# A change to a kernel

A Trainium2 kernel in raw Bass. Each change is traced through the code before it is run; then its result is given, and at the end why.

## The inputs

From the reference program:

~~~python
D_MODEL = 1024
BATCH = 1
SEQ = 256
DEPTH = 2
BRANCH_WIDTH = 512
N_BRANCHES = 3
SWA_Q_HEADS = 8
SWA_KV_HEADS = 2
SWA_GROUP = SWA_Q_HEADS // SWA_KV_HEADS
SWA_HEAD_DIM = BRANCH_WIDTH // SWA_Q_HEADS
WINDOW = 128
N_BUCKETS = 32
MAX_DISTANCE = 128
CONV_CHANNELS = BRANCH_WIDTH
CONV_WIDTH = 31
MLA_HEADS = 8
MLA_Q_RANK = 256
MLA_KV_RANK = 128
MLA_NOPE_DIM = 64
MLA_ROPE_DIM = 32
MLA_V_DIM = BRANCH_WIDTH // MLA_HEADS
ROPE_THETA = 10000.0
Q_BLOCK = 128
D_FF = 4 * D_MODEL
EPS = 1e-6
NEG_INF = -1e30
IN_SPLIT_SIZES = (
    SWA_Q_HEADS * SWA_HEAD_DIM,
    SWA_KV_HEADS * SWA_HEAD_DIM,
    SWA_KV_HEADS * SWA_HEAD_DIM,
    2 * CONV_CHANNELS,
    MLA_Q_RANK,
    MLA_KV_RANK,
    MLA_ROPE_DIM,
    N_BRANCHES * D_MODEL,
)
IN_COLS = sum(IN_SPLIT_SIZES)
IN_SPLIT_POINTS = tuple(sum(IN_SPLIT_SIZES[: i + 1]) for i in range(len(IN_SPLIT_SIZES) - 1))
DEPTH_2 = 1
GRID_W = 64
CTX_LEN = 256
H_RET = 4
RET_DK = 128
RET_DV = 128
RET_W = H_RET * RET_DV
def setup_inputs(seed=0):
    out = dict(first_inputs(seed))
    for name, value in second_inputs(seed + 1).items():
        if name != "x":
            out[name + "_2"] = value
    return out
def setup_inputs(seed=0):
    import zlib
    import numpy as np
    out = dict(_drawn_inputs(seed))
    spreads = {}
    factors = {'swa_sinks': 5.902,
     'g_q_norm': 4.025,
     'g_kv_norm': 3.303,
     'b_conv_ln': 3.579,
     'norm_mix_post_2': 4.203,
     'norm_ffn_post_2': 6.246,
     'gdn_a_log_2': 2.812,
     'ret_gn_w_2': 4.008,
     'gdn_norm_w_2': 4.677}
    for name, (base, spread) in spreads.items():
        noise = np.random.default_rng([zlib.crc32(name.encode()), seed]).standard_normal(out[name].shape)
        drawn = base * np.exp(spread * noise) if base else spread * noise
        out[name] = jnp.asarray(drawn.astype(out[name].dtype))
    for name, factor in factors.items():
        out[name] = (out[name] * factor).astype(out[name].dtype)
    return out
~~~

## The kernel

This version passes the check below. Parts that the changes do not touch are left out, as marked.

~~~python
from contextlib import ExitStack
import numpy as np
import concourse.bass as bass
import concourse.mybir as mybir
ALU = mybir.AluOpType
ACT = mybir.ActivationFunctionType
AX = mybir.AxisListType
F32 = mybir.dt.float32
I32 = mybir.dt.int32
F32R = mybir.dt.float32r
P = 128
D = 1024
T = 256
KT = D // P
LAYERS = 2
# ... lines 16 to 22 left out
CHUNK = 4096
SLOTS = 4
# ... lines 25 to 92 left out
def tables():
# ... lines 94 to 114 left out
    for n in range(7):
        b = 1 << n
        pair = (i[:, None] // (2 * b)) == (i[None, :] // (2 * b))
# ... lines 118 to 127 left out
    put("cos2", np.cos(ang).astype(np.float32).reshape(2, P, 64).transpose(1, 0, 2).reshape(P, 128))
    put("sin2", np.sin(ang).astype(np.float32).reshape(2, P, 64).transpose(1, 0, 2).reshape(P, 128))
# ... lines 130 to 138 stand in the diff
def at(l, per_layer, n):
    return l * per_layer + n
def build(nc, stream, experts, params_once, params_layer, consts, positions, ctx_t, x_t, small, wt_rows, out):
    with ExitStack() as ctx:
        def sb(name, shape, dt=F32):
            return ctx.enter_context(nc.sbuf_tensor(name, shape, dt))
        def sem(name):
            return ctx.enter_context(nc.semaphore(name))
# ... lines 147 to 150 left out
        def placed(name, at_, dims, dt=F32R):
            return nc.alloc_sbuf_tensor_at(name, [P, *dims], dt, offset=mem_at + 4 * at_)
# ... lines 153 to 159 left out
        def carve(at_, *dims):
            n = int(np.prod(dims))
            v = arena[:, at_:at_ + n]
            if len(dims) == 1:
                return v
# ... lines 165 to 171 stand in the diff
        ckvT = carve(10240, 2, T)
        csq = carve(24568, 3, T)
# ... lines 174 to 176 left out
        yT = carve(15872, 12, T)
# ... lines 178 to 185 left out
        hx = carve(26112, KT, T)
        sq_in = carve(26112, KT, T)
        ARENA_AT = SLOTS * CHUNK
        slot_raw = [placed(f"slot_{n}", CHUNK * n, [CHUNK], F32) for n in range(SLOTS)]
        slot_lo = [placed(f"slot_{n}_rest", CHUNK * n, [CHUNK]) for n in range(SLOTS)]
        w_hi = placed("weights_rounded", ARENA_AT + 16384, [3, CHUNK // 2])
        hm_hi = placed("h_mlp_rounded", ARENA_AT + 26112, [KT, T])
        hm_lo = placed("h_mlp_rest", ARENA_AT + 23552, [KT, T])
        ff_hi = placed("ff_rounded", ARENA_AT, [FF_TILES, T])
# ... lines 195 to 200 stand in the diff
        bias = sb("bias", [P, HEADS, 384])
        rope_at = -(-nc.sbuf_base // 32) * 32
# ... lines 203 to 229 left out
        landed = [sem(f"chunk_landed_{s}") for s in range(SLOTS)]
        used = [sem(f"chunk_used_{s}") for s in range(SLOTS)]
        full = [sem(f"bank_full_{b}") for b in range(2)]
        free = [sem(f"bank_free_{b}") for b in range(2)]
# ... lines 234 to 244 left out
        s_bs = sem("bias_rows_stored")
# ... lines 246 to 249 left out
        s_h = sem("h_ready")
# ... lines 251 to 255 left out
        s_rot = sem("rotary_done")
# ... lines 257 to 263 left out
        s_pv = sem("heads_done")
        s_y = sem("y_copied")
# ... lines 266 to 268 left out
        s_yc = sem("y_conv_ready")
        s_mg = sem("merged_ready")
        s_st = sem("sums_of_squares_full")
        s_hd = sem("hidden_ready")
        s_hh = sem("hidden_rounded")
# ... lines 274 to 279 stand in the diff
            def __init__(self, eng, s):
# ... lines 281 to 288 left out
        def bank_of(name):
            return PAIR_AT[name] % 2
        def pair(name):
            return ps[:, bank_of(name), :].rearrange("p (h t) -> p h t", h=2)
        def wait_free(eng, name, l):
            eng.wait_ge(free[bank_of(name)], at(l, BANK_PAIRS, PAIR_AT[name] // 2 + 1))
        def wait_read(eng, name, l):
            eng.wait_ge(free[bank_of(name)], at(l, BANK_PAIRS, PAIR_AT[name] // 2 + 2))
        def wait_full(eng, name, l):
            eng.wait_ge(full[bank_of(name)], at(l, BANK_PAIRS, PAIR_AT[name] // 2 + 1))
        def wait_chunk(pe, l, c):
            pe.wait_ge(landed[c % SLOTS], at(l, 16 * LAYER_CHUNKS // SLOTS, 16 * (c // SLOTS + 1)))
# ... lines 301 to 305 left out
        ORDER = [LAYER_AT + c for c in range(LAYERS * LAYER_CHUNKS)]
# ... lines 307 to 311 left out
        far = carve(10752, 2 * C // 8, 2 * C)
# ... lines 313 to 319 stand in the diff
                pe.wait_ge(s_reach, 2 if i < 2 else 3)
                m = near if i < 2 else far
                m = m.rearrange("p q k -> p (q k)")
                for j in range(QG):
                    o = (QG * (i if i < 2 else i - 2) + j) * 512
                    mm = nc.tensor.matmul(ps[N_BUCKETS * j:N_BUCKETS * (j + 1), 2 + i, :], bias_w[:, :], m[:, o:o + 512], start=True, stop=True)
                mm.then_inc(s_bf, 1)
        def copy_bias_tile(act, i):
            act.wait_ge(s_bf, i + 1)
            nc.scalar.copy(bias_tile(i), ps[:, 2 + i, :]).then_inc(s_bc, 1)
        def store_bias(sp):
            sp.wait_ge(s_bc, 6)
            rows = bias_rows.rearrange("(q g) h k -> q (g h) k", g=QG)
            for j in range(QG):
                for i in range(6):
                    src = bias_tile(i)[N_BUCKETS * j:N_BUCKETS * (j + 1), :]
                    if i < 2:
                        q0 = 4 * (QG * i + j)
                        dst = rows[q0:q0 + 4, :, 0:128].rearrange("q g k -> g q k")
                        sp.dma_start(dst, src.rearrange("p (q k) -> p q k", q=4)).then_inc(s_bs, 16)
                    else:
                        q0 = 2 * (QG * (i - 2) + j)
                        dst = rows[q0:q0 + 2, :, 128:384].rearrange("q g k -> g q k")
                        sp.dma_start(dst, src.rearrange("p (q k) -> p q k", q=2)).then_inc(s_bs, 16)
        def load_bias(sp):
            sp.wait_ge(s_bs, 16 * 6 * QG)
# ... lines 346 to 560 left out
        def second_tensor(pe):
# ... lines 562 to 564 left out
            def mul(o, lhs, rhs, start, stop, **kw):
                mm = nc.tensor.matmul(o, lhs, rhs, start=start, stop=stop, **kw)
                if pend and start and not stop:
                    mm.then_inc(used[pend.pop()], 1)
                return mm
            def take():
                c = chunk_at[0]
                chunk_at[0] += 1
                pe.wait_ge(landed[c % SLOTS], 16 * (c // SLOTS + 1))
                return slot_raw[c % SLOTS][:, :]
            def spent():
                assert not pend
                pend.append((chunk_at[0] - 1) % SLOTS)
            def done(mm, name):
                mm.then_inc(full2[b2(name)], 1)
# ... lines 580 to 991 left out
        def second_scalar(act):
# ... lines 993 to 1193 left out
            for i in range(4):
                got(act, f"wo{i}")
                A(sq_post[:, 2 * i:2 * i + 2, :], bank2(f"wo{i}", 2), ACT.Square, scale=0.5).then_inc(E_("squares"), 1)
# ... lines 1197 to 1209 left out
        def experts_scalar(act, link):
            A = nc.scalar.activation
            act.wait_ge(E_("tables_full"), 1)
            A(rw[:, 0, :, :], ps[:, 2, 0:P].rearrange("p (t e) -> p t e", t=2), ACT.Exp, scale=-1.0).then_inc(E_("router_exp"), 1)
            for i in range(4):
                act.wait_ge(E_("turned"), i + 1)
                nc.scalar.copy(h2_hi[i // 2][:, 512 * (i % 2):512 * (i % 2) + 512], ps[:, 4 + i, :]).then_inc(E_("h2_rounded"), 1)
# ... lines 1217 to 1221 left out
            def copy_hidden(dst, bank, n):
                act.wait_ge(E_("hidden_turned"), n)
                nc.scalar.copy(dst, ps[:, bank, 0:256].rearrange("p (k s) -> p k s", k=2)).then_inc(E_("hidden_copied"), 1)
            for t in range(2):
                copy_hidden(hidT[:, t, :, :], t, t + 1)
            def copy_gathered(g, i):
                act.wait_ge(E_("gathered"), 4 * g + i + 1)
                nc.scalar.copy(xg[g % 2][:, 2 * i:2 * i + 2, :], ps[:, 1, :].rearrange("p (k s) -> p k s", k=2)).then_inc(E_("gathered_copied"), 1)
            for i in range(4):
                copy_gathered(0, i)
            for i in range(UNITS):
# ... lines 1233 to 1241 left out
                for half in range(2):
# ... lines 1243 to 1245 left out
                    nc.scalar.copy(y_hi[:, 512 * half:512 * half + 512], ps[:, 2 + half, :]).then_inc(E_("y_by_scalar"), 1)
# ... lines 1247 to 1255 left out
            for half in range(2):
                A(y_norm[:, 0, 512 * half:512 * half + 512], ps[:, 4 + half, :], ACT.Identity, scale=y_scale[:, 0:1]).then_inc(E_("y_by_scalar"), 1)
# ... lines 1258 to 1260 left out
        def sync_tail(sp):
            for s in range(SLOTS):
                sp.wait_ge(used[s], NCHUNK // SLOTS + 1)
# ... lines 1264 to 1293 left out
        def second_vector(dve):
            link = Step(dve, E_("vector_step_2"))
            tt, ts, stt = nc.vector.tensor_tensor, nc.vector.tensor_scalar, nc.vector.scalar_tensor_tensor
# ... lines 1297 to 1423 left out
            for n, (q, s, d) in enumerate(RET_STEPS):
# ... lines 1425 to 1435 left out
                dst = r_prev[d][d if q == 0 else 1 - d]
# ... lines 1437 to 1670 left out
            for i in range(4):
                dve.wait_ge(E_("h2_rounded"), i + 1)
                o = slice(512 * (i % 2), 512 * (i % 2) + 512)
                tt(h2_lo[i // 2][:, o], ps[:, 4 + i, :], h2_hi[i // 2][:, o].bitcast(F32), ALU.subtract).then_inc(E_("h2_rest"), 1)
# ... lines 1675 to 1707 left out
            def hidden(dst, src, bank, weight, n):
                dve.wait_ge(E_("silu_done"), n)
                if weight is None:
                    tt(dst, src, ps[:, bank, 256:512], ALU.mult).then_inc(E_("expert_hidden_ready"), 1)
                else:
                    stt(dst, src, weight, ps[:, bank, 256:512], ALU.mult, ALU.mult).then_inc(E_("expert_hidden_ready"), 1)
# ... lines 1714 to 1778 left out
            for i in range(UNITS):
# ... lines 1780 to 1786 left out
                for half in range(2):
                    dve.wait_ge(E_("y_by_scalar"), 2 * i + half + 1)
                    o = slice(512 * half, 512 * half + 512)
                    tt(y_lo[:, o], ps[:, 2 + half, :], y_hi[:, o].bitcast(F32), ALU.subtract).then_inc(E_("y_by_vector"), 1)
# ... lines 1791 to 1805 left out
        def _(sp):
# ... lines 1807 to 1811 left out
            for i, chunk in enumerate(ORDER):
                sp.wait_ge(used[i % SLOTS], i // SLOTS + 1)
                sp.dma_start(slot_raw[i % SLOTS][:, :], stream[chunk]).then_inc(landed[i % SLOTS], 16)
# ... lines 1815 to 1817 left out
                    load_bias(sp)
# ... lines 1819 to 1824 stand in the diff
            ones_m = ones[:, :]
            for s_ in (*used, *free):
                pe.sem_inc(s_, 1)
            pending = []
            def mul(o, lhs, rhs, start, stop):
                mm = nc.tensor.matmul(o, lhs, rhs, start=start, stop=stop)
                if pending and start and not stop:
                    mm.then_inc(used[pending.pop()], 1)
                return mm
            def spent(chunk):
                assert not pending
                pending.append(chunk % SLOTS)
            pe.wait_ge(s_ones, 1)
            for l in range(LAYERS):
                def tiles(name, chunk, offset, lhs_cols, rhs, nk, half, rows=slice(0, P)):
                    for k in range(nk):
                        o = offset + k * lhs_cols
                        mm = mul(pair(name)[rows, half, :], slot_raw[chunk % SLOTS][:, o:o + lhs_cols], rhs(k), k == 0, k == nk - 1)
                    return mm
                def done(mm, name, chunk=None):
                    mm.then_inc(full[bank_of(name)], 1)
# ... lines 1846 to 1857 left out
                for i in range(2):
                    wait_free(pe, f"q{i}", l)
                    for j in range(2):
                        mm = tiles(f"q{i}", 0, (2 * i + j) * 1024, P, gained, KT, j)
                    done(mm, f"q{i}")
# ... lines 1863 to 1869 stand in the diff
                for t in range(2):
                    for k in range(KT):
                        mm = nc.tensor.matmul(pair("kv")[:, 1, t * P:(t + 1) * P], hx[:, k, t * P:(t + 1) * P],
                                              slot_raw[1][:, 1024 + k * P:1024 + (k + 1) * P], start=(k == 0), stop=(k == KT - 1))
                done(mm, "kv")
                wait_free(pe, "cq", l)
                tiles("cq", 1, 2048, P, h, KT, 0)
# ... lines 1877 to 1915 left out
                def scores(n):
# ... lines 1917 to 1925 left out
                    if n == 8:
                        pe.wait_ge(s_rot, at(l, 1, 1))
# ... lines 1928 to 1940 left out
                def weigh(n):
                    hd = n % HEADS
                    pe.wait_ge(s_pt, at(l, 16, n + 1))
                    if n >= 4 and n % 2 == 0:
                        pe.wait_ge(s_y, at(l, 8, n // 2 - 1))
# ... lines 1946 to 1949 left out
                    nc.tensor.matmul(y[:, 0:P], v(0), pT[:, n % 2, 0:P], start=True, stop=True)
# ... lines 1951 to 2022 stand in the diff
                    else:
                        nc.tensor.matmul(o, hi, x_hi, start=start, stop=False)
                    mm = nc.tensor.matmul(o, hi, x_lo, start=False, stop=False)
                    if first and n:
                        mm.then_inc(s_wu, 1)
                    return nc.tensor.matmul(o, lo, x_hi, start=False, stop=stop)
                for i in range(16):
# ... lines 2030 to 2032 left out
                    wait_free(pe, f"up{i}", l)
# ... lines 2034 to 2040 stand in the diff
                    done(mm, f"up{i}")
                    if i % 2 == 1:
                        spent(c)
                    if i == 1:
                        pe.wait_ge(s_sq, at(l, 9, 9))
                        for k in range(KT):
                            mm = mul(ps[:, SUM_BANK, 0:T], ones_m, sq_mlp[:, k, :], k == 0, k == KT - 1)
# ... lines 2048 to 2066 left out
        def gate_conv_var(act, l):
# ... lines 2068 to 2072 left out
            mm.then_inc(s_yc, 1)
        @block.scalar
        def _(act):
            link = Step(act, a_chain)
            for l in range(LAYERS):
# ... lines 2078 to 2089 left out
                if l == 0:
                    act.wait_ge(s_load, 16 * 4)
                    nc.scalar.activation(csil[:, :, 0], vec[:, VP["c"]:VP["c"] + 8], ACT.Exp, scale=-1.0)
                    nc.scalar.activation(csil[:, :, 1], vec[:, VP["c_ctx"]:VP["c_ctx"] + 8], ACT.Exp, scale=-1.0).then_inc(s_sil, 1)
                wait_full(act, "kv", l)
                nc.scalar.copy(kv[:, :, :], pair("kv")).then_inc(free[bank_of("kv")], 1)
# ... lines 2096 to 2099 left out
                nc.scalar.activation(csq[:, 0:2, :], pair("cq"), ACT.Square).then_inc(s_cq, 1)
                nc.scalar.copy(cqT[:, :, :], pair("cq")).then_inc(free[bank_of("cq")], 1)
                wait_full(act, "ckv", l)
                nc.scalar.activation(csq[:, 2, :], pair("ckv")[:, 0, :], ACT.Square).then_inc(s_cq, 1)
                nc.scalar.copy(ckvT[:, 0, :], pair("ckv")[:, 0, :])
                link(nc.scalar.copy(ckvT[64:96, 1, :], pair("ckv")[64:96, 1, :]))
                act.sem_inc(free[bank_of("ckv")], 1)
# ... lines 2107 to 2110 left out
                for i in range(4):
# ... lines 2112 to 2117 left out
                    nc.scalar.activation(tanh_g[:, i % 2, :], pair(f"u{i}")[:, 1, :], ACT.Tanh, scale=0.5).then_inc(s_tg, 1)
                if l == 0:
                    act.wait_ge(s_ang, 1)
# ... lines 2121 to 2126 stand in the diff
                    act.sem_inc(free[bank_of(f"qup{i}")], 1)
                    act.sem_inc(s_up, 1)
                for i in range(4):
                    wait_full(act, f"kup{i}", l)
                    link(nc.scalar.copy(kcat[0:64, 2 * i:2 * i + 2, :], pair(f"kup{i}")[0:64]))
                    act.sem_inc(free[bank_of(f"kup{i}")], 1)
                    act.sem_inc(s_up, 1)
                for t in range(2):
                    wait_full(act, f"vup{t}", l)
# ... lines 2136 to 2150 stand in the diff
                        mm = nc.scalar.activation(probs[:, n % 3, a:e], probs[:, n % 3, a:e], ACT.Exp,
                                                  bias=nmax[:, n % 3, t:t + 1], accum_out=esum[:, n % 3, t:t + 1])
# ... lines 2153 to 2155 left out
                def copy_turned(n):
                    act.wait_ge(s_tf, at(l, 16, n + 1))
                    if n >= 2:
                        act.wait_ge(s_pv, at(l, 16, n - 1))
                    nc.scalar.copy(pT[:, n % 2, :], ps[:, T_BANK + n % 2, 0:384]).then_inc(s_pt, 1)
                def copy_y(m):
# ... lines 2162 to 2195 stand in the diff
                for i in range(16):
                    wait_full(act, f"up{i}", l)
                    if i >= 2:
                        act.wait_ge(s_hd, at(l, 16, i - 1))
                    nc.scalar.activation(relu[:, i % 2, :], ps[:, bank_of(f"up{i}"), :], ACT.Relu).then_inc(free[bank_of(f"up{i}")], 1)
                    wait_read(act, f"up{i}", l)
                    nc.scalar.activation(ff_hi[:, 2 * i:2 * i + 2, :], relu[:, i % 2, :].rearrange("p (h t) -> p h t", h=2), ACT.Square).then_inc(s_hh, 1)
# ... lines 2203 to 2208 left out
        def _(dve):
            link = Step(dve, v_chain)
            tt, ts, stt = nc.vector.tensor_tensor, nc.vector.tensor_scalar, nc.vector.scalar_tensor_tensor
# ... lines 2212 to 2218 left out
            def bias_masks():
# ... lines 2220 to 2237 left out
                tt(bias_w[:, :].rearrange("p (g h) -> p g h", g=QG), own[:, :].rearrange("p (o h) -> p o h", o=1).broadcast_to([P, QG, HEADS]),
                   group[:, :].rearrange("p (g o) -> p g o", o=1).broadcast_to([P, QG, HEADS]), ALU.mult).then_inc(s_reach, 1)
# ... lines 2240 to 2272 left out
            for l in range(LAYERS):
# ... lines 2274 to 2279 left out
                def q_scaled(i):
                    wait_full(dve, f"q{i}", l)
                    tt(qT[:, 2 * i:2 * i + 2, :], pair(f"q{i}"), over_tokens(2), ALU.mult).then_inc(free[bank_of(f"q{i}")], 1)
# ... lines 2283 to 2288 left out
                z.then_inc(s_h, 1)
# ... lines 2290 to 2295 left out
                def glu(i):
                    dve.wait_ge(s_tg, at(l, 4, i + 1))
                    stt(upad[:, i, CONV_W - 1:], tanh_g[:, i % 2, :], 1.0, pair(f"u{i}")[:, 0, :], ALU.add, ALU.mult).then_inc(free[bank_of(f"u{i}")], 1)
# ... lines 2299 to 2302 left out
                ts(stat[:, 0, :], pair("c_norm")[:, 0, :], 1.0 / 256, EPS, ALU.mult, ALU.add)
                link(ts(stat[:, 1, :], pair("c_norm")[:, 1, :], 1.0 / 128, EPS, ALU.mult, ALU.add))
                dve.sem_inc(free[bank_of("c_norm")], 1)
                nc.vector.reciprocal(stat[:, :, :], stat[:, :, :]).then_inc(s_var, 1)
                dve.wait_ge(s_std, at(l, 3, 2))
                for k in range(2):
                    stt(cqT[:, k, :], cqT[:, k, :], L_(l, "g_q", k), stat[:, 0, :], ALU.mult, ALU.mult)
# ... lines 2310 to 2315 stand in the diff
                def wide(a, n):
                    return a.rearrange("p (o t) -> p o t", o=1).broadcast_to([32, n, T])
# ... lines 2318 to 2332 left out
                dve.sem_inc(s_rot, 1)
                taps = [(k, w) for w in range(CONV_W) for k in range(4)]
                tap_at = [0]
                def conv_steps(n):
                    for k, w in taps[tap_at[0]:tap_at[0] + n]:
                        u = upad[:, k, w:w + T]
                        tap = half_w[:, k * CONV_W + w:k * CONV_W + w + 1]
                        if w == 0:
                            z = ts(conv[:, k, :], u, tap, L_(l, "b_dw", k), ALU.mult, ALU.add)
                        else:
                            z = stt(conv[:, k, :], u, tap, conv[:, k, :], ALU.mult, ALU.add)
                        if k == 3:
                            link(z)
                        tap_at[0] += 1
                def soften(n):
# ... lines 2348 to 2355 left out
                    scale = 64 ** -0.5 if n < 8 else 96 ** -0.5
# ... lines 2357 to 2366 left out
                def normalise(n):
# ... lines 2368 to 2372 left out
                    for t, (a, e) in enumerate(SEG):
                        z = ts(probs[:, n % 3, a:e], probs[:, n % 3, a:e], esum[:, n % 3, t:t + 1], None, ALU.mult)
                    z.then_inc(s_pn, 1)
# ... lines 2376 to 2392 stand in the diff
                nc.vector.reciprocal(stat[:, 0, :], stat[:, 0, :]).then_inc(s_var, 1)
                dve.wait_ge(s_std, at(l, 3, 3))
# ... lines 2395 to 2433 stand in the diff
                    rest_half(i + 3)
# ... lines 2435 to 2437 left out
                for n in range(19, 34):
# ... lines 2439 to 2441 left out
                    if n in (21, 25, 29, 33):
                        wait_full(dve, f"down{i}", l)
                        xs = xT[:, 2 * i:2 * i + 2, :]
                        y = relu[:, i % 2, :].rearrange("p (h t) -> p h t", h=2)
                        tt(y, pair(f"down{i}"), over_tokens(2), ALU.mult).then_inc(free[bank_of(f"down{i}")], 1)
                        wait_read(dve, f"down{i}", l)
                        tt(xs, xs, y, ALU.add).then_inc(s_end, 1)
# ... lines 2449 to 2466 left out
def _features(w, first, count, width=P):
    return [_tiles(w, np.arange(first + i * width, first + (i + 1) * width)) for i in range(count)]
def _layer_stream(w_in, w_q_up, w_kv_up, w_branch, w_out, w_up, w_down):
    r = np.arange
    parts = [_tiles(w_in, np.concatenate([r(64 * j, 64 * j + 64), r(64 * (j + 4), 64 * (j + 4) + 64)])) for j in range(4)]
    parts += _features(w_in, 512, 1) + _features(w_in, 640, 1) + _features(w_in, 1792, 2)
    c2 = _features(w_in, 2048, 1) + [_tiles(w_in, r(2176, 2208))]
    c2 += [_tiles(w_q_up, r(96 * h, 96 * h + 96)) for h in range(8)]
    c2 += [_tiles(w_kv_up, r(128 * h, 128 * h + 64)) for h in range(8)]
    c2 += [_tiles(w_kv_up, np.concatenate([r(128 * h + 64, 128 * h + 128) for h in range(8)]))]
# ... lines 2477 to 2485 stand in the diff
    r = np.arange
    S = 2064
    parts = [_tiles(w_in, r(0, 512)), _tiles(w_in, r(512, 1024))]
    parts += _features(w_in, 1024, 8)
    rest = [_tiles(w_in, r(S, S + 512))]
    rest += _features(w_in, S + 1024, 4) + _features(w_in, S + 512, 4) + _features(w_in, S + 1536, 4)
# ... lines 2492 to 2498 left out
def arrays_of(i):
# ... lines 2500 to 2507 left out
    gate = np.concatenate([a["w_gate_2"][0], a["w_sh_gate_2"]])
# ... lines 2509 to 2552 left out
~~~

## The check

Each version is built for the chip and then run in the instruction-level simulator with its race detector on. The run must end, and the outputs must be finite and agree with the reference within bounds. A version can fail by a data race, a semaphore race, a deadlock, NaN or inf, wrong values, a read of memory that it has not written, or a refusal by the build. The simulator fills memory that was never written with NaN and refuses most reads of bytes that still belong to an earlier tile.

## Change 1, to the kernel above

~~~diff
--- before.py
+++ after.py
@@ -130,9 +130,15 @@
     return t
 PAIRS = (["q0", "q1", "kv", "cq", "ckv"] + ["u0", "u1", "c_norm", "u2", "u3"]
          + [f"qup{i}" for i in range(4)] + [f"kup{i}" for i in range(4)] + ["vup0", "vup1"]
-         + [f"gate{i}" for i in range(12)][:10] + ["conv_mean", "gate10", "conv_var", "gate11"]
-         + [f"branch{i}" for i in range(12)] + [f"out{i}" for i in range(4)]
+         + [f"gate{i}" for i in range(10)] + [f"branch{i}" for i in range(4)]
+         + ["gate10", "conv_mean", "gate11", "conv_var"] + [f"branch{i}" for i in range(4, 12)] + [f"out{i}" for i in range(4)]
          + [f"up{i}" for i in range(16)] + [f"down{i}" for i in range(4)])
+UNIT = 1024
+GATE_UNITS = [*range(20), *range(24, 28)]
+UNITS_IN_LAYER = 44
+VECTOR_UNITS = [u for u in range(UNITS_IN_LAYER) if u not in GATE_UNITS]
+ROUNDED = 28
+RESTS = 13
 PAIR_AT = {name: n for n, name in enumerate(PAIRS)}
 assert len(PAIRS) % 2 == 0
 BANK_PAIRS = len(PAIRS) // 2
@@ -165,7 +171,7 @@
             names = "abc"[:len(dims)]
             return v.rearrange(f"p ({' '.join(names)}) -> p {' '.join(names)}", **dict(zip(names, dims)))
         gates = carve(0, 24, T)
-        merged = carve(6144, KT, T)
+        merged = carve(0, KT, T)
         qT = carve(8192, 4, T)
         kv = carve(9216, 2, T)
         cqT = carve(9728, 2, T)
@@ -195,6 +201,23 @@
         ff_lo = placed("ff_rest", ARENA_AT + 8192, [FF_TILES, T])
         sq_mlp = carve(14336, KT, T)
         SUM_BANK = 6
+        hx_hi = placed("h_rounded", ARENA_AT + 6144, [KT, T])
+        hx_lo = placed("h_rest", ARENA_AT + 26112, [KT, T])
+        yb_hi = placed("y_branch_rounded", ARENA_AT + 10752, [12, T])
+        yb_lo = placed("y_branch_rest", ARENA_AT + 15872, [12, T])
+        merged_hi = placed("merged_rounded", ARENA_AT + 13824, [KT, T])
+        merged_lo = placed("merged_rest", ARENA_AT, [KT, T])
+        unit_at = [16896, 23552, 24576, 22528, 10752, 11776, 12800]
+        unit_hi = [placed(f"unit_rounded_{n}", ARENA_AT + a, [UNIT]) for n, a in enumerate(unit_at)]
+        def rounded_home(u):
+            if u >= 36:
+                return unit_hi[4 + u % 3]
+            return unit_hi[3 if u >= 20 and u % 3 == 0 else u % 3]
+        def unit_home(tiles, u):
+            a = (u % 4) * UNIT
+            return tiles[(5 + u // 4) % SLOTS][:, a:a + UNIT]
+        def y_tile(b):
+            return 4 * (0, 2, 1)[b]
         def x_gained(l):
             return carve(23552 if l else 6144, KT, T)
         bias_at = -(-nc.sbuf_base // 32) * 32
@@ -274,6 +297,7 @@
         s_wh = sem("weights_rounded_ready")
         s_wl = sem("weights_rest_ready")
         s_wu = sem("weights_half_used")
+        s_ul = sem("unit_rest_by_gpsimd")
         s_end = sem("x_ready")
         s_out = sem("out_stored")
         class Step:
@@ -313,7 +337,7 @@
         bias_rows = nc.dram_tensor("bias_rows", (C, HEADS, 384), F32, kind="Internal").ap()
         QG = P // N_BUCKETS
         def bias_tile(i):
-            return carve(6144 + 512 * i, 512) if i < 4 else carve(20088 + 512 * (i - 4), 512)
+            return carve(512 * i, 512) if i < 4 else carve(20088 + 512 * (i - 4), 512)
         def bias_tiles(pe):
             pe.wait_ge(s_reach, 1)
             for i in range(6):
@@ -1819,6 +1843,10 @@
             sync_tail(sp)
         @block.gpsimd
         def _(pool):
+            for l in range(LAYERS):
+                for g, u in enumerate(GATE_UNITS):
+                    pool.wait_ge(s_wh, at(l, UNITS_IN_LAYER + 32, u + 1))
+                    nc.gpsimd.tensor_tensor(unit_home(slot_lo, u), unit_home(slot_raw, u), rounded_home(u)[:, :].bitcast(F32), ALU.subtract).then_inc(s_ul, 1)
             spare_loads(pool)
         @block.tensor
         def _(pe):
@@ -1863,7 +1891,7 @@
                     if l and i == 0:
                         sums_in()
                 spent(0)
-                pe.wait_ge(s_h, at(l, 5, 1))
+                pe.wait_ge(s_h, at(l, RESTS, 1))
                 wait_chunk(pe, l, 1)
                 wait_free(pe, "kv", l)
                 tiles("kv", 1, 0, P, h, KT, 0)
@@ -1951,72 +1979,80 @@
                     nc.tensor.matmul(y[:, P:T], v(0), pT[:, n % 2, P:2 * P], start=True, stop=False)
                     mm = nc.tensor.matmul(y[:, P:T], v(1), pT[:, n % 2, 2 * P:3 * P], start=False, stop=True)
                     mm.then_inc(s_pv, 1)
-                half_at = [0]
-                def gate_half():
-                    g = half_at[0]
-                    half_at[0] += 1
-                    if g >= 24:
-                        return
-                    name, c = f"gate{g // 2}", 5 + g // 4
-                    if g % 4 == 0:
-                        wait_chunk(pe, l, c)
+                def unit(u, parts):
+                    if u in GATE_UNITS:
+                        pe.wait_ge(s_ul, at(l, len(GATE_UNITS), GATE_UNITS.index(u) + 1))
+                    else:
+                        pe.wait_ge(s_wl, at(l, len(VECTOR_UNITS) + 32, VECTOR_UNITS.index(u) + 1))
+                    hi, lo = rounded_home(u), unit_home(slot_lo, u)
+                    m = 0
+                    for dst, count, xs in parts:
+                        for k in range(count):
+                            x_hi, x_lo = xs(k)
+                            w = slice(m * P, (m + 1) * P)
+                            mul(dst, hi[:, w], x_hi, k == 0, False)
+                            mm = nc.tensor.matmul(dst, hi[:, w], x_lo, start=False, stop=False)
+                            if m == 0 and u:
+                                mm.then_inc(s_wu, 1)
+                            mm = nc.tensor.matmul(dst, lo[:, w], x_hi, start=False, stop=k == count - 1)
+                            m += 1
+                    if u % 4 == 3:
+                        spent(5 + u // 4)
+                    return mm
+                def gate_unit(g):
+                    u = GATE_UNITS[g]
+                    name = f"gate{g // 2}"
+                    if g == 0:
+                        pe.wait_ge(s_h, at(l, RESTS, 2))
                     if g % 2 == 0:
                         wait_free(pe, name, l)
-                    mm = tiles(name, c, (g % 4) * 1024, P, h, KT, g % 2)
+                    mm = unit(u, [(pair(name)[:, g % 2, :], KT, lambda k: (hx_hi[:, k, :], hx_lo[:, k, :]))])
                     if g % 2 == 1:
                         done(mm, name)
-                    if g % 4 == 3:
-                        spent(c)
+                def branch_units(b):
+                    pe.wait_ge(s_h, at(l, RESTS, 3 + b))
+                    for i in range(4 * b, 4 * b + 4):
+                        name = f"branch{i}"
+                        wait_free(pe, name, l)
+                        y = lambda k: (yb_hi[:, 4 * b + k, :], yb_lo[:, y_tile(b) + k, :])
+                        u = (20, 28, 32)[b] + i % 4
+                        done(unit(u, [(pair(name)[:, j, :], 4, y) for j in range(2)]), name)
                 for i in range(19):
                     if i < 16:
                         scores(i)
-                    gate_half()
+                    gate_unit(i)
                     if 2 <= i < 18:
                         turn(i - 2)
                     if i >= 3:
                         weigh(i - 3)
-                gate_half()
+                gate_unit(19)
+                branch_units(0)
+                gate_unit(20)
+                gate_unit(21)
                 pe.wait_ge(s_cv, at(l, 1, 1))
                 wait_free(pe, "conv_mean", l)
                 for k in range(4):
                     mm = mul(pair("conv_mean")[:, 0, :], ones_m, conv[:, k, :], k == 0, k == 3)
                 done(mm, "conv_mean")
-                gate_half()
-                gate_half()
+                gate_unit(22)
+                gate_unit(23)
                 pe.wait_ge(s_cc, at(l, 1, 1))
                 wait_free(pe, "conv_var", l)
                 for k in range(4):
                     mm = mul(pair("conv_var")[:, 0, :], ones_m, upad[:, k, 0:T], k == 0, k == 3)
                 done(mm, "conv_var")
-                gate_half()
-                gate_half()
-                for b in range(3):
-                    n = (0, 2, 1)[b]
-                    if b == 0:
-                        pe.wait_ge(s_y, at(l, 8, 8))
-                    if b == 2:
-                        pe.wait_ge(s_yc, at(l, 1, 1))
-                    wait_chunk(pe, l, 11 + b)
-                    for i in range(4):
-                        name = f"branch{4 * b + i}"
-                        wait_free(pe, name, l)
-                        for j in range(2):
-                            mm = tiles(name, 11 + b, (2 * i + j) * 512, P, lambda k: yT[:, 4 * n + k, :], 4, j)
-                        done(mm, name)
-                    spent(11 + b)
-                pe.wait_ge(s_mg, at(l, 1, 1))
+                branch_units(1)
+                branch_units(2)
+                def merged_parts(k):
+                    pe.wait_ge(s_h, at(l, RESTS, 6 + k // 2))
+                    return merged_hi[:, k, :], merged_lo[:, k, :]
                 for i in range(4):
-                    c = 14 + i // 2
-                    if i % 2 == 0:
-                        wait_chunk(pe, l, c)
                     wait_free(pe, f"out{i}", l)
                     for j in range(2):
-                        mm = tiles(f"out{i}", c, (i % 2 * 2 + j) * 1024, P, lambda k: merged[:, k, :], KT, j)
+                        mm = unit(36 + 2 * i + j, [(pair(f"out{i}")[:, j, :], KT, merged_parts)])
                     done(mm, f"out{i}")
-                    if i % 2 == 1:
-                        spent(c)
                 def three(o, n, k, lo, x_hi, x_lo, start, stop, first):
-                    pe.wait_ge(s_wl, at(l, 32, n + 1))
+                    pe.wait_ge(s_wl, at(l, len(VECTOR_UNITS) + 32, len(VECTOR_UNITS) + n + 1))
                     hi = w_hi[:, n % 3, k * P:(k + 1) * P]
                     if first:
                         mul(o, hi, x_hi, start, False)
@@ -2034,7 +2070,7 @@
                     for j in range(2):
                         for k in range(KT):
                             if i == 0 and j == 0:
-                                pe.wait_ge(s_h, at(l, 5, 2 + k // 2))
+                                pe.wait_ge(s_h, at(l, RESTS, 10 + k // 2))
                             o = (i % 2 * 2 + j) * 1024 + k * P
                             mm = three(pair(f"up{i}")[:, j, :], i, j * KT + k, slot_lo[c % SLOTS][:, o:o + P], hm_hi[:, k, :], hm_lo[:, k, :],
                                        k == 0, k == KT - 1, j == 0 and k == 0)
@@ -2121,6 +2157,8 @@
                     nc.scalar.activation(rope_cs[64:96, 0, :], turns[64:96, 0, :], ACT.Sin)
                     nc.scalar.activation(rope_cs[64:96, 1, :], turns[64:96, 1, :], ACT.Sin,
                                          scale=cst[64:96, CP["rope_sign"]:CP["rope_sign"] + 1]).then_inc(s_sin, 1)
+                act.wait_ge(s_h, at(l, RESTS, 1))
+                nc.scalar.copy(hx_hi[:, :, :], hx[:, :, :]).then_inc(s_hh, 1)
                 for i in range(4):
                     wait_full(act, f"qup{i}", l)
                     link(nc.scalar.copy(qcat[0:96, 2 * i:2 * i + 2, :], pair(f"qup{i}")[0:96]))
@@ -2136,15 +2174,22 @@
                     link(nc.scalar.copy(vm[:, t, :], ps[:, bank_of(f"vup{t}"), :]))
                     act.sem_inc(free[bank_of(f"vup{t}")], 1)
                     act.sem_inc(s_up, 1)
-                gate_at = [0]
-                def gate_tanh():
-                    g = gate_at[0]
-                    gate_at[0] += 1
+                def gate_tanh(g):
+                    if l == 0 and g == 0:
+                        act.wait_ge(s_bs, 16 * 6 * QG)
                     wait_full(act, f"gate{g}", l)
-                    if g == 11:
-                        nc.scalar.activation(gates[:, 2 * g:2 * g + 2, :], pair(f"gate{g}"), ACT.Tanh, scale=0.5).then_inc(free[bank_of(f"gate{g}")], 1)
-                    else:
-                        nc.scalar.activation(gates[:, 2 * g:2 * g + 2, :], pair(f"gate{g}"), ACT.Tanh, scale=0.5).then_inc(free[bank_of(f"gate{g}")], 1)
+                    nc.scalar.activation(gates[:, 2 * g:2 * g + 2, :], pair(f"gate{g}"), ACT.Tanh, scale=0.5).then_inc(free[bank_of(f"gate{g}")], 1)
+                def round_unit(u):
+                    wait_chunk(act, l, 5 + u // 4)
+                    if u >= 3:
+                        act.wait_ge(s_wu, at(l, UNITS_IN_LAYER - 1 + 31, u - 2))
+                    nc.scalar.copy(rounded_home(u)[:, :], unit_home(slot_raw, u)).then_inc(s_wh, 1)
+                def round_y(b):
+                    n = y_tile(b)
+                    nc.scalar.copy(yb_hi[:, 4 * b:4 * b + 4, :], yT[:, n:n + 4, :]).then_inc(s_hh, 1)
+                def round_merged(i):
+                    act.wait_ge(s_mg, at(l, 4, i + 1))
+                    nc.scalar.copy(merged_hi[:, 2 * i:2 * i + 2, :], merged[:, 2 * i:2 * i + 2, :]).then_inc(s_hh, 1)
                 def exps(n):
                     act.wait_ge(s_nm, at(l, 16, n + 1))
                     for t, (a, e) in enumerate(SEG):
@@ -2162,34 +2207,66 @@
                     act.wait_ge(s_pv, at(l, 16, 2 * m + 2))
                     y = m if m < 4 else 4 + m
                     nc.scalar.copy(yT[:, y, :], ps[:, Y_BANK + m % 2, 0:T]).then_inc(s_y, 1)
+                round_unit(0)
+                act.wait_ge(s_rot, at(l, 1, 1))
+                round_unit(1)
                 for i in range(19):
                     if i < 16:
                         exps(i)
                     if i % 2 == 1:
-                        gate_tanh()
+                        gate_tanh(i // 2)
                     if 2 <= i < 18:
                         copy_turned(i - 2)
                     if i >= 4 and i % 2 == 0:
                         copy_y((i - 4) // 2)
-                gate_tanh()
+                    round_unit(i + 2)
+                    if i == 16:
+                        act.wait_ge(s_y, at(l, 8, 4))
+                        act.wait_ge(s_pv, at(l, 16, 14))
+                        round_y(0)
+                round_unit(21)
+                gate_tanh(9)
+                round_unit(22)
+                act.wait_ge(s_y, at(l, 8, 8))
+                round_y(1)
+                for u in range(23, 28):
+                    round_unit(u)
+                gate_tanh(10)
+                round_unit(28)
                 gate_conv(act, l)
-                gate_tanh()
+                round_unit(29)
+                gate_tanh(11)
                 gate_conv_var(act, l)
-                gate_tanh()
+                round_unit(30)
+                act.wait_ge(s_yc, at(l, 1, 1))
+                round_y(2)
+                for u in range(31, 36):
+                    round_unit(u)
+                round_merged(0)
+                round_unit(36)
+                round_merged(1)
+                round_unit(37)
+                round_merged(2)
+                round_merged(3)
+                round_unit(38)
+                round_unit(39)
                 def round_half(n):
                     c = 16 + n // 2
                     wait_chunk(act, l, c)
                     if n >= 3:
-                        act.wait_ge(s_wu, at(l, 31, n - 2))
+                        act.wait_ge(s_wu, at(l, UNITS_IN_LAYER - 1 + 31, UNITS_IN_LAYER - 1 + n - 2))
                     nc.scalar.copy(w_hi[:, n % 3, :], slot_raw[c % SLOTS][:, (n % 2) * 2048:(n % 2) * 2048 + 2048]).then_inc(s_wh, 1)
-                act.wait_ge(s_mg, at(l, 1, 1))
-                for n in range(3):
-                    round_half(n)
                 for i in range(4):
+                    if i < 2:
+                        round_unit(40 + 2 * i)
                     wait_read(act, f"out{i}", l)
                     for k in (2 * i, 2 * i + 1):
                         z = nc.scalar.activation(hm_hi[:, k, :], xT[:, k, :], ACT.Identity, scale=L_(l, "g_mlp", k))
                     z.then_inc(s_hh, 1)
+                    if i < 2:
+                        round_unit(41 + 2 * i)
+                    if i:
+                        round_half(i - 1)
                 nc.scalar.activation(sq_mlp[:, :, :], xT[:, :, :], ACT.Square).then_inc(s_sq, 1)
                 if l == LAYERS - 1:
                     act.dma_start(ctxT, ctx_t).then_inc(E_("loads2"), 16)
@@ -2310,6 +2387,8 @@
                 stt(ckvT[:, 0, :], ckvT[:, 0, :], L_(l, "g_kv", 0), stat[:, 1, :], ALU.mult, ALU.mult).then_inc(s_cn, 1)
                 glu(2)
                 glu(3)
+                dve.wait_ge(s_hh, at(l, ROUNDED, 1))
+                tt(hx_lo[:, :, :], hx[:, :, :], hx_hi[:, :, :].bitcast(F32), ALU.subtract).then_inc(s_h, 1)
                 swap = [(i + 16) % 32 for i in range(32)]
                 cos, sin = rope_cs[64:96, 0, :], rope_cs[64:96, 1, :]
                 dve.wait_ge(s_sin, 1)
@@ -2376,17 +2455,62 @@
                 for i in range(17):
                     if i < 16:
                         soften(i)
-                    conv_steps(8)
+                    conv_steps(6)
                     if i >= 1:
                         normalise(i - 1)
+                def rest_unit(u):
+                    dve.wait_ge(s_wh, at(l, UNITS_IN_LAYER + 32, u + 1))
+                    tt(unit_home(slot_lo, u), unit_home(slot_raw, u), rounded_home(u)[:, :].bitcast(F32), ALU.subtract).then_inc(s_wl, 1)
+                def rest_y(b):
+                    n = y_tile(b)
+                    dve.wait_ge(s_hh, at(l, ROUNDED, 2 + b))
+                    tt(yb_lo[:, n:n + 4, :], yT[:, n:n + 4, :], yb_hi[:, 4 * b:4 * b + 4, :].bitcast(F32), ALU.subtract).then_inc(s_h, 1)
+                def rest_half(n):
+                    c = 16 + n // 2
+                    dve.wait_ge(s_wh, at(l, UNITS_IN_LAYER + 32, UNITS_IN_LAYER + n + 1))
+                    o = slice((n % 2) * 2048, (n % 2) * 2048 + 2048)
+                    tt(slot_lo[c % SLOTS][:, o], slot_raw[c % SLOTS][:, o], w_hi[:, n % 3, :].bitcast(F32), ALU.subtract).then_inc(s_wl, 1)
+                def gated(i):
+                    b, n = i // 4, i % 4
+                    name = f"branch{i}"
+                    wait_full(dve, name, l)
+                    if n == 0:
+                        wait_read(dve, f"gate{(3, 7, 11)[b]}", l)
+                    g = gates[:, 2 * i:2 * i + 2, :]
+                    stt(g, g, 1.0, pair(name), ALU.add, ALU.mult).then_inc(free[bank_of(name)], 1)
+                    if b:
+                        m = merged[:, 2 * n:2 * n + 2, :]
+                        wait_read(dve, name, l)
+                        z = tt(m, m, g, ALU.add)
+                        if b == 2:
+                            z.then_inc(s_mg, 1)
+                def rest_merged(i):
+                    o = slice(2 * i, 2 * i + 2)
+                    dve.wait_ge(s_hh, at(l, ROUNDED, 5 + i))
+                    tt(merged_lo[:, o, :], merged[:, o, :], merged_hi[:, o, :].bitcast(F32), ALU.subtract).then_inc(s_h, 1)
+                rest_unit(20)
+                rest_y(0)
+                rest_unit(21)
+                conv_steps(8)
+                rest_unit(22)
+                gated(0)
+                rest_unit(23)
+                conv_steps(4)
+                gated(1)
+                conv_steps(4)
+                gated(2)
                 conv_steps(len(taps))
                 dve.sem_inc(s_cv, 1)
+                gated(3)
+                rest_y(1)
+                rest_unit(28)
                 wait_full(dve, "conv_mean", l)
                 link(ts(stat[:, 0, :], pair("conv_mean")[:, 0, :], 1.0 / 512, None, ALU.mult))
                 dve.sem_inc(free[bank_of("conv_mean")], 1)
                 for k in range(4):
                     z = tt(conv[:, k, :], conv[:, k, :], stat[:, 0, :], ALU.subtract)
                 z.then_inc(s_cl, 1)
+                rest_unit(29)
                 wait_full(dve, "conv_var", l)
                 link(ts(stat[:, 0, :], pair("conv_var")[:, 0, :], 1.0 / 512, EPS, ALU.mult, ALU.add))
                 dve.sem_inc(free[bank_of("conv_var")], 1)
@@ -2395,39 +2519,47 @@
                 for k in range(4):
                     z = tt(conv[:, k, :], conv[:, k, :], stat[:, 0, :], ALU.mult)
                 z.then_inc(s_cl, 1)
-                for b in range(3):
-                    n = (0, 2, 1)[b]
-                    for i in range(4):
-                        name = f"branch{4 * b + i}"
-                        wait_full(dve, name, l)
-                        if b == 0 and i == 0:
-                            wait_read(dve, "gate11", l)
-                        g = gates[:, 8 * n + 2 * i:8 * n + 2 * i + 2, :]
-                        if b == 0:
-                            stt(merged[:, 2 * i:2 * i + 2, :], g, 1.0, pair(name), ALU.add, ALU.mult).then_inc(free[bank_of(name)], 1)
-                        else:
-                            stt(g, g, 1.0, pair(name), ALU.add, ALU.mult).then_inc(free[bank_of(name)], 1)
-                            wait_read(dve, name, l)
-                            z = tt(merged[:, 2 * i:2 * i + 2, :], merged[:, 2 * i:2 * i + 2, :], g, ALU.add)
-                z.then_inc(s_mg, 1)
-                def rest_half(n):
-                    c = 16 + n // 2
-                    dve.wait_ge(s_wh, at(l, 32, n + 1))
-                    o = slice((n % 2) * 2048, (n % 2) * 2048 + 2048)
-                    tt(slot_lo[c % SLOTS][:, o], slot_raw[c % SLOTS][:, o], w_hi[:, n % 3, :].bitcast(F32), ALU.subtract).then_inc(s_wl, 1)
+                rest_unit(30)
+                gated(4)
+                rest_unit(31)
+                gated(5)
+                rest_y(2)
+                rest_unit(32)
+                gated(6)
+                rest_unit(33)
+                gated(7)
+                rest_unit(34)
+                rest_unit(35)
+                gated(8)
+                rest_merged(0)
+                rest_unit(36)
+                gated(9)
+                rest_merged(1)
+                gated(10)
+                rest_unit(37)
+                rest_merged(2)
+                gated(11)
+                rest_merged(3)
+                rest_unit(38)
+                rest_unit(39)
                 for i in range(4):
                     wait_full(dve, f"out{i}", l)
                     xs = xT[:, 2 * i:2 * i + 2, :]
                     stt(xs, pair(f"out{i}"), 0.5, xs, ALU.mult, ALU.add).then_inc(free[bank_of(f"out{i}")], 1)
-                    if i < 3:
-                        rest_half(i)
+                    if i < 2:
+                        rest_unit(40 + 2 * i)
                     wait_read(dve, f"out{i}", l)
-                    dve.wait_ge(s_hh, at(l, 20, i + 1))
+                    dve.wait_ge(s_hh, at(l, ROUNDED, 9 + i))
                     for k in (2 * i, 2 * i + 1):
                         z = stt(hm_lo[:, k, :], xT[:, k, :], L_(l, "g_mlp", k), hm_hi[:, k, :].bitcast(F32), ALU.mult, ALU.subtract)
                     z.then_inc(s_h, 1)
+                    if i < 2:
+                        rest_unit(41 + 2 * i)
+                    if i in (1, 2):
+                        rest_half(i - 1)
+                rest_half(2)
                 for i in range(16):
-                    dve.wait_ge(s_hh, at(l, 20, 4 + i + 1))
+                    dve.wait_ge(s_hh, at(l, ROUNDED, 12 + i + 1))
                     r = relu[:, i % 2, :].rearrange("p (h t) -> p h t", h=2)
                     link(tt(r, r, r, ALU.mult))
                     tt(ff_lo[:, 2 * i:2 * i + 2, :], r, ff_hi[:, 2 * i:2 * i + 2, :].bitcast(F32), ALU.subtract).then_inc(s_hd, 1)
@@ -2477,9 +2609,9 @@
     u = []
     for i in range(4):
         u += _features(w_in, 768 + 128 * i, 1) + _features(w_in, 1280 + 128 * i, 1)
-    rest = _features(w_in, 2208, 24)
-    for n in (0, 2, 1):
-        rest += _features(w_branch[n], 0, 8)
+    g = _features(w_in, 2208, 24)
+    g = g[0:8] + g[16:24] + g[8:16]
+    rest = g[:20] + _features(w_branch[0], 0, 8) + g[20:] + _features(w_branch[2], 0, 8) + _features(w_branch[1], 0, 8)
     rest += _features(w_out, 0, 8) + _features(w_up, 0, 32) + _features(w_down, 0, 8)
     return np.concatenate([_chunks(parts), _chunks(c2), _chunks(u), _chunks(rest)])
 def _mix_stream(w_in, w_ret, w_gdn, w_o):
~~~

### Trace

1. Diff in order.
- PAIRS: branch0-3 move ahead of gate10; new unit constants.
- `merged` moves 6144 → 0, onto gates 0-7.
- New aliases: hx_hi 6144, hx_lo 26112, yb_hi 10752, yb_lo 15872, merged_hi 13824, merged_lo 0, seven unit homes.
- New semaphore s_ul. Bias tiles 0-3 move 6144 → 0.
- GpSimd gains 24 subtractions per layer, before `spare_loads`.
- PE: s_h waits recount; gates, branches and outs become three-term products.
- ACT: roundings of h, units, y and merged.
- DVE: rests, with `gated` in place and conv taps in other portions.
- Stream: gate columns and branches reordered.

2. Pair order. Counts: 20 before the gates, 30 after gate9, branch0-3 at 30-33, gate10 34, conv_mean 35, gate11 36, conv_var 37, branch4-11 38-45, out 46-49, up to 65, down to 69. That is 70, even. PE issues units 0-19, `branch_units(0)`, gate10, conv_mean, gate11, conv_var, branches, outs: the same order. Each pair waits for the release of pair n-2, so the bank counts advance one at a time.

3. Stream against units. `g[:20]` fills units 0-19; eight 512-column features of branch 0 fill 20-23; `g[20:]` fills 24-27; branch 2 fills 28-31, branch 1 32-35, w_out 36-43. So chunks 5-15. `(20, 28, 32)[b] + i % 4` fits. `g[0:8] + g[16:24] + g[8:16]` puts branch 2's gates second; `y_tile` gives 0, 8, 4, and copy_y puts heads 8-15 into tiles 8-11. All agree.

4. Semaphore totals per layer.
- s_h: 1 + hx_lo 1 + y 3 + merged 4 + hm 4 = 13 = RESTS; waits 1, 2, 3+b, 6+k//2, 10+k//2 match DVE issue order.
- s_hh: 1+3+4+4+16 = 28; waits 1, 2+b, 5+i, 9+i, 13+i match ACT order.
- s_wh: 44+32. ACT rounds 0..43 in order; round_half(0) follows unit 43 at i=1.
- s_wl: 20+32. DVE order is 20-23, 28-39, 40, 41, 42, 43, then halves: the VECTOR_UNITS order.
- s_ul: 24, GpSimd alone. s_mg: 4, from gated(8..11).
- s_wu: 43 + 31.
Each of these has one incrementing engine in the printed code, so no wait can be met by another's increment.

5. Is a rounded home overwritten while read? The s_wu increment sits on the second matmul of unit u; the Trainium skill's TensorE page says matmuls start and complete in program order, so s_wu = u means units up to u-1 are done. round_unit(u) waits u-2, hence unit u-3 is finished, and homes repeat every three. Unit 21 takes home 3, last shared with nothing printed. Unit 36 takes 10752, over yb_hi tiles 0-3 (b=0, done at unit 23); unit 37 over tiles 4-7 (done at 31, wait gives 34); unit 38 over tiles 8-11 (b=2): its wait of 36 means unit 35 is finished. Closed by `act.wait_ge(s_wu, ... u - 2)`.

6. Home 0 spans 16896-17920, which is yT tiles 4-7. Can the convolution write them while unit 18 is read? `gate_conv` follows conv_mean, behind unit 25 on PE. The detailed lines of gate_conv are left out, but s_yc can come only after conv_var in the printed chain. Tiles 0-3 and 8-11 do not meet home 0.

7. In-place rests. hx_lo covers hx: DVE writes it after glu(3), which waits for s_tg of u3, which follows u3 full on PE, so every earlier product on hx is done; ACT's copy is covered by `s_hh ... 1`. yb_lo covers yT with the same n. ACT reads its own yT only after s_y 4, s_y 8 and s_yc. merged_lo covers merged, written after ACT's s_hh 5+i. Each closes on a printed wait.

8. hx_hi at 6144 covers x_gained(0). PE reads that for q0, q1; ACT copies after u3 full, later on PE. The bias tiles that lay there now lie at 0, and gate 0 waits `s_bs, 16 * 6 * QG` = 384, all 24 stores. What else lies at 0-2048 during the bias work (`near` is left out) cannot be seen; the printed lines show only that tile 0 is copied after the matmuls counted by s_bf 1.

9. yb_hi at 10752. Before it, far ended there long ago. round_y(0) waits s_pv 14, so scores of all heads are past and weigh(13) is complete; whichever left-out tile sits at 10752-11776 is not printed. round_y(1) follows s_y 8, all heads. merged_hi follows too; sq_mlp (14336) is written after out3 is read.

10. Late overlap: hm_lo 23552-25600 covers homes 1 and 2, last used at unit 35, and is written after out0. hm_hi covers hx_lo, last used at unit 27. w_hi (16384-22528) is first written after ACT's wait on out1, past all branches. unit_hi[1] and [2] wait s_rot, so rotary scratch is past; csq (24568) was consumed by c_norm.

11. Deadlock, attention loop. At i, ACT's round_unit(i+2) needs unit i begun. Unit i needs its rest from GpSimd, rounded at ACT i-2. The bank for gate g needs gate_tanh(g-2), ACT iteration 2g-3. No cycle. At i=16 s_pv 14 comes from PE iteration 16, whose unit 16 was rounded at 14.

12. Deadlock, middle. rest_unit(22) needs round_unit(22): unit 20 begun, which needs rest 20 and s_h 3, both earlier on DVE. Round 26 needs unit 24 begun: gate10's bank needs gated(2). DVE reaches it after rest 23, whose round needs unit 21. Round 28 needs unit 26, behind conv_mean: that needs s_cv and gated(3), both ahead of rest_unit(28). Round 29 needs unit 27; s_cl 1 precedes rest 29 on DVE, so gate_conv is not blocked. Round 30 needs unit 28 with s_h 4, already given.

13. Deadlock, end. rest 35 needs unit 33 begun: branch9's bank from gated(7), earlier. rest 36 needs unit 34 begun: bank from gated(8), earlier. rest 37 needs unit 35: gated(9), earlier. Round 38 needs unit 36: s_h 6 and rest 36 done. rest 40 needs unit 38; its bank was freed by gated(11). rest 42 needs unit 40: out0's stt freed its bank. No cycle.

14. DVE values. gated(0-3) write merged in place. gated(4) reads it after wait_read(branch4), and gated(8) reads what gated(4)'s uncounted `tt` wrote, after wait_read(branch8): a later DVE instruction's completion, and the skill names the VectorE queue strict FIFO. Conv taps: 17·6+8+4+4 = 118 of 124, the remainder runs before s_cv and ends at k=3 with `link`.

15. GpSimd operands are SBUF only, the core's own partitions, so its lack of PSUM access does not bite. Slot reuse: `spent(5 + u // 4)` is popped on the next starting matmul, after PE read hi and lo, and PE had waited s_ul or s_wl. The removed wait_chunk moves to round_unit, reaching GpSimd and DVE through s_wh.

16. Weighing: no fault follows from the printed lines. The riskiest new access is yb_hi and the homes over attention buffers, closed by the s_pv and s_wu waits; the left-out carves keep some doubt. The forecast is a pass.

Verdict before the run: it passes the check (chance of passing: 77 in 100).

### Result

The version passed the check.

## Why change 1 passed

A near version failed with a data race:

~~~text
RaceCondition: Single-core race (core 0)
READ(unit_rounded_6_75) without proper synchronization with prior op WRITE(unit_rounded_6_75) which is Activation instruction #179, but this READ is only synchronized with Activation instructions through #178.
Prior Instruction I-15450 : ACT TensorCopy wait:S[weights_half_used]>=39 out=[dt.float32r@unit_rounded_6_75_set:[[1024, 128], [1, 1024]]] in=[dt.float32@slot_3_53_set+1024:[[4096, 128], [1, 1024]]]  update:S[weights_rounded_ready]++1
[cut]
~~~

From that version to this one:

~~~diff
--- before.py
+++ after.py
@@ -2264,8 +2264,8 @@
                         z = nc.scalar.activation(hm_hi[:, k, :], xT[:, k, :], ACT.Identity, scale=L_(l, "g_mlp", k))
                     z.then_inc(s_hh, 1)
-                    if i < 3:
-                        round_half(i)
                     if i < 2:
                         round_unit(41 + 2 * i)
+                    if i:
+                        round_half(i - 1)
                 nc.scalar.activation(sq_mlp[:, :, :], xT[:, :, :], ACT.Square).then_inc(s_sq, 1)
                 if l == LAYERS - 1:
~~~

The change puts two kinds of rounding on one counter. `round_unit` and `round_half` both end in `.then_inc(s_wh, 1)`, while the vector side waits by position: `rest_unit(u)` for `u + 1`, `rest_half(n)` for `UNITS_IN_LAYER + n + 1`. From the code, such a wait is sound only if ScalarE issues units 0 to 43 before any half.

The line that keeps this is `if i: round_half(i - 1)`, placed after `round_unit(41 + 2 * i)`. The order becomes 40, 41, 42, 43, half 0, half 1, half 2, which matches the vector queue.

The near version had `if i < 3: round_half(i)` ahead of `round_unit(41 + 2 * i)`, giving 40, half 0, 41. The 42nd increment in layer 0 then came from half 0. The message's write fits unit 41: 41 % 3 = 2 gives `unit_rounded_6`, chunk 15 gives slot 3, offset 1024, and `wait:S[weights_half_used]>=39` is 41 - 2. The reader is likely `rest_unit(41)`, waiting for 42; the message does not print it. Its finding, ordered through Activation #178 while the write is #179, is that one missing increment.

The trace in hindsight. The forecast was right. Step 4 decided it: "ACT rounds 0..43 in order; round_half(0) follows unit 43 at i=1" is the order the near version breaks, though the last step named the yb_hi and unit homes as the riskiest access instead. Steps 6, 8 and 9 leaned on left-out lines: `gate_conv`, `near`, and the tiles at 10752. The simulator's pass settles those doubts for the checker; no run here shows the chip.

To carry over. When two kinds of work increment one semaphore and consumers wait by position, list the producer's issue order across the point where one kind gives way to the other, and check each wait value against the increment that actually brings it.
